# Stick-breaking attention with causal multiscale pooling, gated merge and final RMS norm

A Trainium2 kernel in Tile, and a series of changes to it. Each change is traced through the code, then its result is given.

The kernel takes the rows of `x` in reversed order, normalises and modulates them into `hT`, and multiplies by column tiles of `w_in`, with each fp32 operand split into a high and a low F32R part. Intermediate results (`u_d`, `v_d`, `sa_d`, `sb_d`, `pb_d`, `ga_d`) go through DRAM tiles. The pooling branch runs in pool `pb`. The attention loop in pool `at` steps over 64 units of head pair, head and query block pair, and interleaves score rows, transposes, products with V and pieces of the remaining projections, while the last phase in pool `fin` merges both branches and applies `w_out`. Semaphores come from the tracked accesses of each tile, a tile of a full tag waits for the release of an earlier one, and matmuls and transposes issued while `pinned[0]` is true keep program order.

## The reference

~~~python
import jax, jax.numpy as jnp
from jax import lax
import numpy as np
D_MODEL = 1024
BATCH = 1
SEQ = 1024
DEPTH = 1
N_HEADS = 16
HEAD_DIM = D_MODEL // N_HEADS
D_ATTN = N_HEADS * HEAD_DIM
BLOCK_Q = 128
SB_SCALE = HEAD_DIM ** -0.5
POOL_WINDOWS = (2, 4, 8, 16)
N_POOL_GROUPS = len(POOL_WINDOWS)
D_POOL = D_MODEL
POOL_GROUP_DIM = D_POOL // N_POOL_GROUPS
SPLITS = (D_ATTN, D_ATTN, D_ATTN, D_ATTN, D_POOL, D_POOL, D_MODEL, D_MODEL)
IN_COLS = sum(SPLITS)
EPS = 1e-6
kernel_name = "hybrid_stickbreak_pool_block"
def rms_norm(x, gain):
    xf = x.astype(jnp.float32)
    y = xf * lax.rsqrt(jnp.mean(xf * xf, axis=-1, keepdims=True) + EPS)
    return (y * gain.astype(jnp.float32)).astype(x.dtype)
def stick_breaking_attention(q, k, v):
    S = q.shape[2]
    outs = []
    for i in range(S // BLOCK_Q):
        q0, q1 = i * BLOCK_Q, (i + 1) * BLOCK_Q
        qb = q[:, :, q0:q1]
        kb = k[:, :, :q1]
        vb = v[:, :, :q1]
        z = jnp.einsum('bhqd,bhkd->bhqk', qb, kb).astype(jnp.float32) * SB_SCALE
        q_pos = jnp.arange(q0, q1)[:, None]
        k_pos = jnp.arange(q1)[None, :]
        mask = k_pos < q_pos
        log_1m_beta = jnp.where(mask, -jax.nn.softplus(z), 0.0)
        suffix = lax.cumsum(log_1m_beta, axis=3, reverse=True) - log_1m_beta
        w = jnp.where(mask, jnp.exp(jax.nn.log_sigmoid(z) + suffix), 0.0)
        outs.append(jnp.einsum('bhqk,bhkd->bhqd', w.astype(vb.dtype), vb))
    return jnp.concatenate(outs, axis=2)
def multiscale_causal_pool(u, pool_w, pool_scale):
    B, S, _ = u.shape
    uf = u.astype(jnp.float32)
    pos_count = jnp.arange(S) + 1
    diffs = []
    for g, win in enumerate(POOL_WINDOWS):
        ug = uf[:, :, g * POOL_GROUP_DIM:(g + 1) * POOL_GROUP_DIM]
        cs = jnp.cumsum(ug, axis=1)
        cs_shift = jnp.pad(cs, ((0, 0), (win, 0), (0, 0)))[:, :S]
        count = jnp.minimum(pos_count, win).astype(jnp.float32)[None, :, None]
        diffs.append((cs - cs_shift) / count - ug)
    d = jnp.stack(diffs, axis=2).astype(u.dtype)
    mixed = jnp.einsum('bsgc,gcd->bsgd', d, pool_w).reshape(B, S, D_POOL)
    return mixed * pool_scale
def hybrid_layer(x, c, norm_gain, w_ada, b_ada, w_in, pool_w, pool_scale,
                 w_branch_a, w_branch_b, w_out):
    B, S, D = x.shape
    mod = jax.nn.silu(c) @ w_ada + b_ada
    shift, scale, gate = jnp.split(mod, 3, axis=-1)
    h = rms_norm(x, norm_gain) * (1.0 + scale[:, None, :]) + shift[:, None, :]
    proj = h @ w_in
    offs = np.cumsum(SPLITS)[:-1].tolist()
    q, k, v, z_a, u, z_b, m_a, m_b = jnp.split(proj, offs, axis=-1)
    to_heads = lambda t: t.reshape(B, S, N_HEADS, HEAD_DIM).transpose(0, 2, 1, 3)
    attn = stick_breaking_attention(to_heads(q), to_heads(k), to_heads(v))
    attn = attn.transpose(0, 2, 1, 3).reshape(B, S, D_ATTN)
    p_a = (attn * jax.nn.silu(z_a)) @ w_branch_a
    pooled = multiscale_causal_pool(u, pool_w, pool_scale)
    p_b = (pooled * jax.nn.silu(z_b)) @ w_branch_b
    merged = jax.nn.sigmoid(m_a) * p_a + jax.nn.sigmoid(m_b) * p_b
    out = merged @ w_out
    return x + gate[:, None, :] * out
def setup_inputs(seed: int = 0) -> dict:
    key = jax.random.key(seed)
    ks = jax.random.split(key, 13)
    f32 = jnp.float32
    nrm = lambda k, shape, s: jax.random.normal(k, shape, f32) * s
    return {
        "x": nrm(ks[0], (BATCH, SEQ, D_MODEL), 1.0),
        "c": nrm(ks[1], (BATCH, D_MODEL), 1.0),
        "norm_gain": 1.0 + nrm(ks[2], (DEPTH, D_MODEL), 0.05),
        "w_ada": nrm(ks[3], (DEPTH, D_MODEL, 3 * D_MODEL), 0.5 * D_MODEL ** -0.5),
        "b_ada": nrm(ks[4], (DEPTH, 3 * D_MODEL), 0.01),
        "w_in": nrm(ks[5], (DEPTH, D_MODEL, IN_COLS), D_MODEL ** -0.5),
        "pool_w": nrm(ks[6], (DEPTH, N_POOL_GROUPS, POOL_GROUP_DIM, POOL_GROUP_DIM), POOL_GROUP_DIM ** -0.5),
        "pool_scale": 1.0 + nrm(ks[7], (DEPTH, D_POOL), 0.1),
        "w_branch_a": nrm(ks[8], (DEPTH, D_ATTN, D_MODEL), D_ATTN ** -0.5),
        "w_branch_b": nrm(ks[9], (DEPTH, D_POOL, D_MODEL), D_POOL ** -0.5),
        "w_out": nrm(ks[10], (DEPTH, D_MODEL, D_MODEL), D_MODEL ** -0.5),
        "final_gain": 1.0 + nrm(ks[11], (D_MODEL,), 0.05),
    }
def reference(x, c, norm_gain, w_ada, b_ada, w_in, pool_w, pool_scale,
              w_branch_a, w_branch_b, w_out, final_gain):
    for l in range(DEPTH):
        x = hybrid_layer(x, c, norm_gain[l], w_ada[l], b_ada[l], w_in[l], pool_w[l],
                         pool_scale[l], w_branch_a[l], w_branch_b[l], w_out[l])
    return rms_norm(x, final_gain)
_drawn_inputs = setup_inputs
def setup_inputs(seed=0):
    import zlib
    import numpy as np
    out = dict(_drawn_inputs(seed))
    spreads = {}
    factors = {'norm_gain': 5.294, 'b_ada': 8.0, 'pool_scale': 5.329}
    for name, (base, spread) in spreads.items():
        noise = np.random.default_rng([zlib.crc32(name.encode()), seed]).standard_normal(out[name].shape)
        drawn = base * np.exp(spread * noise) if base else spread * noise
        out[name] = __import__('jax').numpy.asarray(drawn.astype(out[name].dtype))
    for name, factor in factors.items():
        out[name] = (out[name] * factor).astype(out[name].dtype)
    return out
~~~

## The kernel

This version passes the check below.

~~~python
from contextlib import ExitStack
from itertools import cycle
import concourse.bass as bass
import concourse.tile as tile
from concourse import mybir
from concourse._compat import with_exitstack
from concourse.masks import make_identity
F32 = mybir.dt.float32
F32R = mybir.dt.float32r
AF = mybir.ActivationFunctionType
ALU = mybir.AluOpType
PSUM = bass.MemoryType.PSUM
P = 128
D = 1024
S = 1024
KB = D // P
NP = 8
QUANTA = (70,) * 8
GATES = (0, 1, 2, 1, 2, 1, 1, 2)
HT_ORDER = ((0, 0), (0, 2), (1, 0), (1, 2), (0, 1), (0, 3), (1, 1), (1, 3))
LEAD = {0: 3, 1: 3, 2: 3, 3: 3}
NBE = (4, 4)
SHARE = (7,) * 8
DEPTH = 2
FIRST = (32, 30)
Z_TAGS = ("z",)
BANKS = {"pj": 2, "z": 3, "av": 1, "tr": 2}
NWT = 4
PLAIN = 8
LO_V = (1, 1, 1, 1, 1, 1, 1, 0)
LO_PB = (1, 1, 1, 1, 1, 1, 2, 2)
HD = 64
BUSY = (6, 3, 3, 3, 6, 2, 0, 2)
EPS = 1e-6
WINDOWS = (2, 4, 8, 16)
CQ, CK, CV, CZA, CU, CZB, CMA, CMB = (8 * i for i in range(8))
@with_exitstack
def block_kernel(ctx, tc, a, out):
    nc = tc.nc
    v, act, gp = nc.vector, nc.scalar, nc.gpsimd
    def pool(name, **kw):
        return tc.tile_pool(name=name, bufs=1, reuse_waits="tile", **kw)
    const = ctx.enter_context(pool("const"))
    big = ctx.enter_context(pool("big"))
    wts = ctx.enter_context(pool("wts"))
    dram = ctx.enter_context(tc.tile_pool(name="dram", bufs=1, space=bass.MemoryType.DRAM))
    psp = ctx.enter_context(tc.tile_pool(name="psp", bufs=2, space=PSUM))
    def bank(tag, name):
        return psp.tile([P, 512], F32, tag=tag, bufs=BANKS[tag], name=name)
    ga_d = dram.tile([NP, P, S], F32, name="ga_d")
    sa_d = dram.tile([KB, P, S], F32, name="sa_d")
    g_d = dram.tile([1, D], F32, name="g_d")
    v_d = dram.tile([NP, P, 8, 4 * HD], F32, name="v_d")
    sb_d = dram.tile([KB, P, S], F32, name="sb_d")
    pb_d = dram.tile([KB, P, S], F32, name="pb_d")
    u_d = dram.tile([KB, P, S], F32, name="u_d")
    wl_d = dram.tile([5 * KB, P, D], F32, name="wl_d")
    ident = const.tile([P, P], F32, name="ident")
    make_identity(nc, ident)
    ones = const.tile([P, P], F32, name="ones")
    gp.memset(ones, 1.0)
    mhalf = const.tile([P, 8], F32, name="mhalf")
    gp.memset(mhalf, -0.5)
    vecs = const.tile([P, 40], F32, name="vecs")
    nc.sync.dma_start(vecs, a["vecs"])
    c_v, gain_v, psc_v = vecs[:, 0:8], vecs[:, 8:16], vecs[:, 16:24]
    bada_v = vecs[:, 24:40]
    pinned = [False]
    def order(op):
        def issue(*args, **kw):
            ins = op(*args, **kw)
            if pinned[0]:
                tc.keep_in_program_order(ins)
        return issue
    mm = order(nc.tensor.matmul)
    def transpose(dst, src):
        order(nc.tensor.transpose)(dst, src, ident)
    def split(src, shape, pl, tag, bufs, hi_eng, lo_eng, name):
        hl = pl.tile([shape[0], 2] + list(shape[1:]), F32R, tag=tag, bufs=bufs, name=name)
        hi, lo = hl[:, 0], hl[:, 1]
        copy_to(hi_eng, hi, src)
        lo_eng.tensor_tensor(lo, src, hi.bitcast(F32), op=ALU.subtract)
        return hi, lo
    def copy_to(eng, dst, src):
        if eng is act:
            act.copy(dst, src)
        elif eng is gp:
            gp.tensor_scalar(dst, src, 1.0, 0.0, op0=ALU.mult, op1=ALU.add)
        else:
            v.tensor_copy(dst, src)
    def load_w(src, name, hi_eng, lo_eng):
        raw = wts.tile([P, KB, P], F32, tag="raw", bufs=2, name=name + "_raw")
        nc.sync.dma_start(raw.rearrange("p k c -> p (k c)"), src)
        return split(raw, [P, KB, P], wts, "whl", 2, hi_eng, lo_eng, name)
    tiles = []
    gates = [c + j for j in range(KB) for c in (CMA, CMB)]
    for p in range(NP):
        tiles += [CK + p, CQ + p] + [gates.pop(0) for _ in range(GATES[p])] + [CZA + p]
    tiles += gates
    early_lo = iter(range(PLAIN, len(tiles)))
    def make_lo(pl, n):
        for _ in range(n):
            i = next(early_lo)
            raw = pl.tile([P, D], F32, tag="lraw", bufs=3, name=f"l{i}_raw")
            nc.sync.dma_start(raw, a["w_in"][tiles[i]])
            hi = pl.tile([P, D], F32R, tag="lhi", bufs=1, name=f"l{i}_hi")
            act.copy(hi, raw)
            v.tensor_sub(raw.bitcast(F32R), raw, hi.bitcast(F32))
            nc.sync.dma_start(wl_d[i], raw)
    def load_parts(i, name):
        if i < PLAIN:
            return load_w(a["w_in"][tiles[i]], name, act, gp)
        raw = wts.tile([P, KB, P], F32, tag="raw", bufs=2, name=name + "_raw")
        nc.sync.dma_start(raw.rearrange("p k c -> p (k c)"), a["w_in"][tiles[i]])
        hl = wts.tile([P, 2, KB, P], F32R, tag="whl", bufs=2, name=name)
        nc.sync.dma_start(hl[:, 1].rearrange("p k c -> p (k c)").bitcast(F32), wl_d[i])
        act.copy(hl[:, 0], raw)
        return hl[:, 0], hl[:, 1]
    def mm3(ps, whl, mhl, kbs, mov, first=True, last=True):
        (wh, wl), (mh, ml) = whl, mhl
        n = len(kbs)
        for i, kb in enumerate(kbs):
            for j, (w, m) in enumerate(((wh, mh), (wh, ml), (wl, mh))):
                mm(
                    ps, w[:, kb], mov(m, kb),
                    start=first and i == 0 and j == 0, stop=last and i == n - 1 and j == 2,
                )
    hT = big.tile([P, 2, KB, S], F32R, tag="hm", bufs=1, name="hT")
    h_hi, h_lo = hT[:, 0], hT[:, 1]
    def hmov(sh):
        return lambda m, kb: m[:, kb, sh * 512:sh * 512 + 512]
    def project(ct, name, use, he, le):
        whl = load_w(a["w_in"][ct], name, he, le)
        for sh in range(2):
            ps = bank("pj", f"{name}_{sh}")
            mm3(ps, whl, (h_hi, h_lo), range(KB), hmov(sh))
            use(sh, ps)
    def sigmoid_out(pl, bufs, dst, name):
        def use(sh, ps):
            sg = pl.tile([P, 512], F32, tag="sg", bufs=bufs, name=f"{name}_sg{sh}")
            act.activation(sg, ps, AF.Sigmoid)
            act.dma_start(dst[:, sh * 512:sh * 512 + 512], sg)
        return use
    def copy_out(pl, bufs, dst, name):
        def use(sh, ps):
            sg = pl.tile([P, 512], F32, tag="sg", bufs=bufs, name=f"{name}_sg{sh}")
            act.copy(sg, ps)
            act.dma_start(dst[:, sh * 512:sh * 512 + 512], sg)
        return use
    early = ExitStack()
    first = early.enter_context(pool("first"))
    with pool("init") as init:
        sig = const.tile([P, 8], F32, name="csig")
        act.activation(sig, c_v, AF.Sigmoid)
        sc = const.tile([P, 8], F32, name="csilu")
        v.tensor_mul(sc, c_v, sig)
        affb = const.tile([P, 8], F32, name="affb")
        v.scalar_tensor_tensor(affb, bada_v[:, 8:16], 1.0, gain_v, ALU.add, ALU.mult)
        mod = [init.tile([P, 2], F32, name=f"mod{kb}") for kb in range(KB)]
        xs = [init.tile([P, D], F32, name=f"x{sb}") for sb in range(4)]
        def load(dst, src):
            tc.keep_in_program_order(nc.sync.dma_start(dst, src))
        def load_x(sb):
            if sb in (4, 6):
                pr = init.tile([P, 2, D], F32, tag="wa", bufs=3, name=f"x{sb}")
                xs.extend([pr[:, 0], pr[:, 1]])
            load(xs[sb], a["x"][sb * P:(sb + 1) * P, :])
        def norm_x(sb):
            st = init.tile([P, 4], F32, tag="st", bufs=4, name=f"st{sb}")
            junk = init.tile([P, D], F32, tag="junk", bufs=1, name=f"junk{sb}")
            act.activation(junk, xs[sb], AF.Square, accum_out=st[:, 0:1])
            gp.tensor_scalar(st[:, 1:2], st[:, 0:1], 1.0 / D, EPS, op0=ALU.mult, op1=ALU.add)
            gp.tensor_tensor(st[:, 2:3], st[:, 1:2], mhalf[:, 0:1], op=ALU.pow)
            v.tensor_scalar_mul(xs[sb], xs[sb], st[:, 2:3])
        was = {}
        def load_mod(kb, parts=1):
            was[kb] = init.tile([P, KB, 2 * P], F32, tag="wa", bufs=3, name=f"wa{kb}")
            n = KB // parts
            for i in range(parts):
                load(was[kb][:, i * n:i * n + n].rearrange("p k c -> p (k c)"), a["w_mod"][kb][:, i * n * 2 * P:(i + 1) * n * 2 * P])
        def modulation(kb):
            if kb == KB:
                return
            wa = was.pop(kb)
            acc = init.tile([P, 2 * P], F32, tag="acc", bufs=2, name=f"acc{kb}")
            v.tensor_scalar_mul(acc, wa[:, 0], sc[:, 0:1])
            for k in range(1, KB):
                v.scalar_tensor_tensor(acc, wa[:, k], sc[:, k:k + 1], acc, ALU.mult, ALU.add)
            mps = bank("av", f"mps{kb}")
            for i in range(2):
                mm(mps[:, i:i + 1], acc[:, i * P:(i + 1) * P], ones[:, 0:1], start=True, stop=True)
            order(act.activation)(mod[kb][:, 0:1], mps[:, 0:1], AF.Identity, bias=bada_v[:, kb:kb + 1])
            order(act.activation)(mod[kb][:, 1:2], mps[:, 1:2], AF.Identity, bias=affb[:, kb:kb + 1], scale=gain_v[:, kb:kb + 1])
        def busy(n, mov=ident):
            for _ in range(n):
                mm(accs[NA - 1][:, :P], ones, mov, start=True, stop=True)
        xts = {}
        def turn_x(sh, kb):
            pt = xts[sh, kb] = bank("tr", f"xt{sh}_{kb}")
            for i in range(4):
                transpose(pt[:, i * P:(i + 1) * P], xs[4 * sh + i][:, kb * P:(kb + 1) * P])
                if (sh, kb) == (0, 0) and i < 3:
                    busy(BUSY[1 + i])
        def make_h(sh, kb, lo_eng):
            hf = init.tile([P, 512], F32, tag="hf", bufs=3, name=f"hf{sh}_{kb}")
            order(act.activation)(hf, xts.pop((sh, kb)), AF.Identity, bias=mod[kb][:, 0:1], scale=mod[kb][:, 1:2])
            sl = slice(sh * 512, sh * 512 + 512)
            order(act.copy)(h_hi[:, kb, sl], hf)
            lo_eng.tensor_sub(h_lo[:, kb, sl], hf, h_hi[:, kb, sl].bitcast(F32))
        NA = 6
        tags = ("pj", "pj", "z", "z", "z", "tr")
        def first_w(i):
            raw = wts.tile([P, KB, P], F32, tag="raw", bufs=2, name=f"wu{i}_raw")
            load(raw.rearrange("p k c -> p (k c)"), a["w_in"][CU + i])
            pl, tag, n = (first, "whl0", NA) if i < NA else (wts, "whl", 2)
            hl = pl.tile([P, 2, KB, P], F32R, tag=tag, bufs=n, name=f"wu{i}")
            order(act.copy)(hl[:, 0], raw)
            gp.tensor_sub(hl[:, 1], raw, hl[:, 0].bitcast(F32))
            return hl[:, 0], hl[:, 1]
        use = [copy_out(first, 3, u_d[i], f"u{i}") for i in range(KB)]
        load_mod(0, 2)
        for sb in range(4):
            load_x(sb)
            norm_x(sb)
        whl, accs = [], [bank(t, f"ua{i}") for i, t in enumerate(tags)]
        h = (h_hi, h_lo)
        pinned[0] = True
        for kb in range(KB + 1):
            kp, sl = kb - 1, slice(0, 512)
            for kind in ("wm" if kb == 0 else "mw"):
                if kind == "m" and kb + 1 < KB:
                    load_mod(kb + 1)
                if kind == "w" and kb < NA:
                    whl.append(first_w(kb))
            todo = [(i, k) for i in range(min(kb, NA)) for k in range(0 if i == kp else kp, kb)]
            for n, (i, k) in enumerate(todo):
                if n == 1:
                    modulation(kb)
                    if kb == 2:
                        busy(BUSY[6])
                mm(accs[i], whl[i][0][:, k], h_hi[:, k, sl], start=k == 0, stop=False)
                mm(accs[i], whl[i][1][:, k], h_hi[:, k, sl], start=False, stop=False)
            if len(todo) < 2:
                if kb < 2:
                    busy(BUSY[4 * kb], was[0][:, 0, :P] if kb == 0 else ident)
                modulation(kb)
            for i, k in todo:
                mm(accs[i], whl[i][0][:, k], h_lo[:, k, sl], start=False, stop=k == KB - 1)
            if kb < KB:
                if kb == 0:
                    turn_x(0, 0)
                make_h(0, kb, gp)
                if kb + 1 < KB:
                    turn_x(0, kb + 1)
                if kb < 2:
                    busy(BUSY[5 + 2 * kb])
        pinned[0] = False
        for i in range(NA, KB):
            whl.append(first_w(i))
        for sb in range(4, 8):
            load_x(sb)
        for i in range(NA):
            use[i](0, accs[i])
        for sb in range(4, 8):
            norm_x(sb)
        for i in range(NA, KB):
            ps = bank("pj", f"u{i}_0")
            mm3(ps, whl[i], h, range(KB), hmov(0))
            use[i](0, ps)
        for kb in range(KB):
            turn_x(1, kb)
            make_h(1, kb, v)
    with pool("vp") as vp:
        def load_wv(hf, k2):
            raw = wts.tile([P, 2, 512], F32, tag="raw", bufs=2, name=f"wv{hf}_{k2}_raw")
            nc.sync.dma_start(raw.rearrange("p k c -> p (k c)"), a["w_v"][hf, k2])
            return split(raw, [P, 2, 512], vp, "wv", 6, act, v, f"wv{hf}_{k2}")
        wv = [[load_wv(0, k2) for k2 in range(4)]]
        for i in reversed(range(KB)):
            ps = bank("pj", f"u{i}_1")
            mm3(ps, whl[i], h, range(KB), hmov(1))
            use[i](1, ps)
            make_lo(vp, 1)
        for hf in range(2):
            if hf == 0:
                wv.append([load_wv(1, k2) for k2 in range(4)])
            for sb in range(8):
                ss = slice(sb * P, (sb + 1) * P)
                ps = bank("pj", f"v{sb}_{hf}")
                for kb in range(KB):
                    hh, hl = h_hi[:, kb, ss], h_lo[:, kb, ss]
                    wh, wl = (w[:, kb % 2] for w in wv[hf][kb // 2])
                    for n, (l, w) in enumerate(((hh, wh), (hh, wl), (hl, wh))):
                        mm(ps, l, w, start=kb == 0 and n == 0, stop=kb == KB - 1 and n == 2)
                vo = vp.tile([P, 8, 2, HD], F32R, tag="vo", bufs=3, name=f"vo{sb}_{hf}")
                pv = ps.rearrange("p (h d) -> p h d", d=HD)
                act.copy(vo[:, :, 0], pv)
                v.tensor_sub(vo[:, :, 1], pv, vo[:, :, 0].bitcast(F32))
                nc.sync.dma_start(
                    v_d[4 * hf:4 * hf + 4, :, sb].rearrange("n p c -> p n c"),
                    vo.rearrange("p (n h) i d -> p n (h i d)", h=2).bitcast(F32),
                )
                make_lo(vp, LO_V[sb])
    early.close()
    with pool("pb") as pb:
        invn = pb.tile([P, 16], F32, name="invn")
        for j in range(16):
            gp.memset(invn[:, j:j + 1], 1.0 / (16 - j))
        gb = pb.tile([P, 2, KB, S], F32R, name="gb")
        for g, win in enumerate(WINDOWS):
            dhl = []
            for cb in range(2):
                j = 2 * g + cb
                u = pb.tile([P, S + 16], F32, tag="u", bufs=2, name=f"u{j}")
                v.memset(u[:, S:], 0.0)
                nc.sync.dma_start(u[:, :S], u_d[j])
                cur, n, step = u, S + 16, 1
                while step < win:
                    nxt = pb.tile([P, S + 16], F32, tag="win", bufs=2, name=f"win{j}_{step}")
                    n -= step
                    v.tensor_add(nxt[:, :n], cur[:, :n], cur[:, step:step + n])
                    cur, step = nxt, 2 * step
                t0 = S - win + 1
                d = pb.tile([P, S], F32, tag="win", bufs=2, name=f"d{j}")
                v.scalar_tensor_tensor(d[:, :t0], cur[:, :t0], 1.0 / win, u[:, :t0], ALU.mult, ALU.subtract)
                tl = pb.tile([P, 16], F32, tag="tl", bufs=2, name=f"tl{j}")
                v.tensor_mul(tl[:, :win - 1], cur[:, t0:S], invn[:, 16 - win + 1:])
                v.tensor_sub(d[:, t0:], tl[:, :win - 1], u[:, t0:S])
                dhl.append(split(d, [P, S], pb, "dhl", 3, v, v, f"dhl{j}"))
            praw = wts.tile([P, 2, 256], F32, tag="raw", bufs=2, name=f"praw{g}")
            nc.sync.dma_start(praw, a["pool_w"][g].rearrange("(k p) d -> p k d", p=P))
            ph, pl_ = split(praw, [P, 2, 256], pb, "phl", 1, v, v, f"phl{g}")
            for ob in range(2):
                j = 2 * g + ob
                zs = [pb.tile([P, 512], F32, tag="zs", bufs=3, name=f"zs{j}_{sh}") for sh in range(2)]
                def silu(sh, ps):
                    act.activation(zs[sh], ps, AF.Sigmoid)
                    v.tensor_mul(zs[sh], ps, zs[sh])
                project(CZB + j, f"wzb{j}", silu, v, gp)
                for sh in range(2):
                    sl = slice(sh * 512, sh * 512 + 512)
                    ps = bank("tr", f"pool{j}_{sh}")
                    for cb in range(2):
                        (dh, dl) = dhl[cb]
                        oc = slice(ob * P, ob * P + P)
                        for i, (w, m) in enumerate(((ph, dh), (ph, dl), (pl_, dh))):
                            mm(ps, w[:, cb, oc], m[:, sl], start=cb == 0 and i == 0, stop=cb == 1 and i == 2)
                    z = zs[sh]
                    v.scalar_tensor_tensor(z, ps, psc_v[:, j:j + 1], z, ALU.mult, ALU.mult)
                    act.copy(gb[:, 0, j, sl], z)
                    v.tensor_sub(gb[:, 1, j, sl], z, gb[:, 0, j, sl].bitcast(F32))
        gacc, bg = (pb.tile([P, S + 16], F32, tag="u", bufs=2, name=n)[:, :D] for n in ("gacc", "bg"))
        nc.sync.dma_start(bg, a["b_gate"].broadcast_to([P, D]))
        for j in range(KB):
            sm = [pb.tile([P, 512], F32, tag="zs", bufs=3, name=f"sm{j}_{sh}") for sh in range(2)]
            whl = load_w(a["w_branch_b"][j], f"wb{j}", v, gp)
            wg = wts.tile([P, D], F32, tag="raw", bufs=2, name=f"wg{j}")
            nc.sync.dma_start(wg, a["w_gate"][j * P:(j + 1) * P, :])
            if j == 0:
                v.tensor_scalar_mul(gacc, wg, sc[:, 0:1])
            else:
                v.scalar_tensor_tensor(gacc, wg, sc[:, j:j + 1], gacc, ALU.mult, ALU.add)
            for sh in range(2):
                ps = bank("pj", f"pb{j}_{sh}")
                mm3(ps, whl, (gb[:, 0], gb[:, 1]), range(KB), hmov(sh))
                act.copy(sm[sh], ps)
                nc.sync.dma_start(pb_d[j][:, sh * 512:sh * 512 + 512], sm[sh])
            make_lo(pb, LO_PB[j])
        for hf in range(2):
            sl = slice(hf * 512, hf * 512 + 512)
            ps = bank("z", f"gate{hf}")
            mm(ps, ones, gacc[:, sl], start=True, stop=True)
            v.tensor_add(bg[:, sl], ps, bg[:, sl])
        nc.sync.dma_start(g_d, bg[0:1, :])
    logits = ExitStack()
    atz = logits.enter_context(pool("atz", side="right"))
    with pool("at") as at:
        pair = {}
        klz = [atz.tile([P, 2, S], F32R, name=f"kl{i}") for i in range(2)]
        for t_ in klz:
            for h in range(2):
                gp.memset(t_[64 * (1 - h):64 * (1 - h) + 64, h].bitcast(F32), 0.0)
        def pair_tiles(p, use):
            def tile_(tag, shape, dt=F32R, pl=atz):
                return pl.tile([P] + shape, dt, tag=tag, bufs=2, name=f"{tag}_{p}")
            if use is use_k:
                pair[p] = dict(kh=tile_("kh", [2, S]), kl=klz[p % 2])
            elif use is use_q:
                pair[p]["q"] = [tile_(f"q{h}", [S]) for h in range(2)]
            elif use is use_za:
                pair[p].update(vv=tile_("vv", [8, 2, 2, HD], pl=at), za=tile_("za", [S], F32, at))
        def half(h):
            return slice(64 * h, 64 * h + 64)
        def use_q(p, sh, ps):
            qs, sl = pair[p]["q"], slice(sh * 512, sh * 512 + 512)
            for h in range(2):
                r, o = half(h), half(1 - h)
                act.copy(qs[h][r, sl], ps[r])
                v.tensor_sub(qs[h][o, sl], ps[r], qs[h][r, sl].bitcast(F32))
        def use_k(p, sh, ps):
            kh, kl, sl = pair[p]["kh"], pair[p]["kl"], slice(sh * 512, sh * 512 + 512)
            for h in range(2):
                r, o = half(h), half(1 - h)
                act.copy(kh[r, h, sl], ps[r])
                v.tensor_sub(kl[r, h, sl], ps[r], kh[r, h, sl].bitcast(F32))
                act.dma_start(kh[o, h, sl].bitcast(F32), kh[r, h, sl].bitcast(F32))
        def load_v(p):
            nc.sync.dma_start(pair[p]["vv"].rearrange("p b h i d -> p (b h i d)").bitcast(F32), v_d[p].rearrange("p b c -> p (b c)"))
        def use_za(p, sh, ps):
            z = pair[p]["za"][:, sh * 512:sh * 512 + 512]
            act.activation(z, ps, AF.Sigmoid)
            v.tensor_mul(z, ps, z)
        def projections():
            todo = []
            gates = [(c + j, j, d_) for j in range(KB) for c, d_ in ((CMA, sa_d), (CMB, sb_d))]
            for p in range(NP):
                todo += [(CK + p, p, use_k), (CQ + p, p, use_q)]
                todo += [gates.pop(0) for _ in range(GATES[p])]
                todo.append((CZA + p, p, use_za))
            todo += gates
            ws = {}
            def load(i):
                if i < len(todo) and i not in ws:
                    ct = todo[i][0]
                    assert ct == tiles[i]
                    ws[i] = load_parts(i, f"w{ct}_{i}")
            for i, (ct, p, use) in enumerate(todo):
                load(i)
                load(i + 1)
                pair_tiles(p, use)
                if use is use_za:
                    load_v(p)
                gate = use not in (use_k, use_q, use_za)
                if gate:
                    out_ = sigmoid_out(wts, 1, use[p], f"m{ct}")
                for sh in range(2):
                    ps = bank("pj", f"p{ct}_{sh}")
                    for kb in range(KB):
                        wh, wl = ws[i]
                        for n, (w, m) in enumerate(((wh, h_hi), (wh, h_lo), (wl, h_hi))):
                            mm(ps, w[:, kb], m[:, kb, sh * 512:sh * 512 + 512], start=kb == 0 and n == 0, stop=kb == KB - 1 and n == 2)
                        if kb < KB - 1:
                            yield (ct, sh, kb)
                    if gate:
                        out_(sh, ps)
                    else:
                        use(p, sh, ps)
                    yield (ct, sh, KB - 1)
                del ws[i]
        def load_ga(sh, ps):
            ga = []
            for p in ps:
                r_ = fing.tile([P, 512], F32, tag="gr", bufs=3, name=f"gr{sh}_{p}")
                (act if sh == 0 else nc.sync).dma_start(r_, ga_d[p][:, sh * 512:sh * 512 + 512])
                g_ = fing.tile([P, 2, 512], F32R, tag="ga", bufs=12, name=f"ga{sh}_{p}")
                act.copy(g_[:, 0], r_)
                v.tensor_sub(g_[:, 1], r_, g_[:, 0].bitcast(F32))
                ga.append(g_)
            return ga
        unit_rows = {}
        z_tags = cycle(Z_TAGS)
        def z_items(u):
            p, h, t = u
            st = pair[p]
            rows = unit_rows[u] = []
            for qb in (2 * t, 2 * t + 1):
                n0 = qb * P
                W = S - n0
                om = atz.tile([P, S], F32, tag="om", bufs=2, name=f"om{p}_{h}_{qb}")
                g = t // 2
                be = at.tile([P, S - 512 * g], F32, tag=f"be{g}", bufs=NBE[g], name=f"be{p}_{h}_{qb}")
                nch = (W + 511) // 512
                b0 = 0
                for i in range(nch):
                    n = -(-((W - b0) // P) // (nch - i)) * P
                    zp = bank(next(z_tags), f"z{p}_{h}_{qb}_{i}")
                    ks, qsl = slice(n0 + b0, n0 + b0 + n), slice(n0, n0 + P)
                    mm(zp[:, :n], st["q"][h][:, qsl], st["kh"][:, h, ks], start=True, stop=False)
                    mm(zp[:, :n], st["q"][h][:, qsl], st["kl"][:, h, ks], start=False, stop=True)
                    act.activation(om[:, b0:b0 + n], zp[:, :n], AF.Sigmoid, scale=-0.125)
                    act.activation(be[:, b0:b0 + n], zp[:, :n], AF.Sigmoid, scale=0.125)
                    b0 += n
                    if i == 0:
                        for tl, fill in ((om, 1.0), (be, 0.0)):
                            gp.affine_select(out=tl[:, :P], in_=tl[:, :P], pattern=[[1, P]], compare_op=ALU.is_gt, fill=fill, base=0, channel_multiplier=-1)
                    if i == nch - 1:
                        v.tensor_tensor_scan(om[:, :W], om[:, :W], om[:, :W], 1.0, ALU.mult, ALU.min)
                        v.tensor_mul(be[:, 1:W], be[:, 1:W], om[:, :W - 1])
                        rows.append(be)
                    yield
        def turn(u, kp):
            p, h, t = u
            rows, k0 = unit_rows[u], 2 * t
            pt = bank("tr", f"wt{p}_{h}_{t}_{kp}")
            blocks, off = [], 0
            for kb in (2 * kp, 2 * kp + 1):
                qn = min(2, kb - k0 + 1)
                for i in range(qn):
                    col = (kb - k0 - i) * P
                    transpose(pt[:, off + i * P:off + (i + 1) * P], rows[i][:, col:col + P])
                blocks.append((kb, off, qn * P))
                off += qn * P
            wt = at.tile([P, 2, 512], F32R, tag="wt", bufs=NWT, name=f"wt{p}_{h}_{t}_{kp}")
            act.copy(wt[:, 0, :off], pt[:, :off])
            v.tensor_sub(wt[:, 1, :off], pt[:, :off], wt[:, 0, :off].bitcast(F32))
            return wt, blocks if kp > t else blocks[::-1]
        def product(u, kp, wt, blocks):
            p, h, t = u
            vv = pair[p]["vv"]
            if kp == t:
                i = units.index(u) % 2
                avs[u] = av_bank[:, 256 * i:256 * i + 256]
            for j, (kb, o, n) in enumerate(blocks):
                for i in range(2):
                    mm(
                        avs[u][:, :n], vv[:, kb, h].rearrange("p a d -> p (a d)"), wt[:, i, o:o + n],
                        start=kp == t and j == 0 and i == 0, stop=kp == 3 and j == 1 and i == 1,
                    )
        def finish(u):
            p, h, t = u
            del unit_rows[u]
            av, r = avs.pop(u), half(h)
            if h == 0:
                both[t] = at.tile([P, 256], F32, tag="tp", bufs=3, name=f"tp{p}_{t}")
            tp = both[t]
            act.copy(tp[r], av[64:128])
            v.tensor_add(tp[r], av[0:64], tp[r])
            if h == 1:
                sl = slice(t * 256, t * 256 + 256)
                gp.tensor_mul(tp, tp, pair[p]["za"][:, sl])
                nc.sync.dma_start(ga_d[p][:, sl], tp)
            if (h, t) == HT_ORDER[-1]:
                del pair[p]
        avs = {}
        av_bank = bank("av", "avs")
        both = {}
        units = [(p, h, t) for p in range(NP) for h, t in HT_ORDER]
        ahead = {}
        for i, u in enumerate(units):
            ahead.setdefault(i - LEAD[u[2]], []).append(u)
        proj = projections()
        def fill(n):
            for _ in range(n):
                if next(proj, None) is None:
                    return
        def n_z(u):
            return 4 if u[2] < 2 else 2
        chunks = [(u, kp) for u in units for kp in range(u[2], 4)]
        turned_ = []
        def turn_next():
            c = len(turned_)
            if c < len(chunks):
                turned_.append(turn(*chunks[c]))
        def av_items(u):
            c = chunks.index((u, u[2]))
            for kp in range(u[2], 4):
                turn_next()
                yield
                product(u, kp, *turned_[c])
                turned_[c] = None
                c += 1
                if kp == 3:
                    finish(u)
                yield
        def first_items():
            for _ in range(DEPTH):
                turn_next()
                yield
        def step(zus, i, quanta):
            gens = [(z_items(zu), n_z(zu)) for zu in zus]
            if i == -1:
                gens.append((first_items(), DEPTH))
            if i >= 0:
                gens.append((av_items(units[i]), 2 * (4 - units[i][2])))
            order = sorted(((k + 0.5) / n, j) for j, (g, n) in enumerate(gens) for k in range(n))
            done = 0
            for k, (_, j) in enumerate(order):
                next(gens[j][0])
                upto = quanta * (k + 1) // len(order)
                fill(upto - done)
                done = upto
            for g, _ in gens:
                assert next(g, None) is None
        fill(FIRST[0])
        pinned[0] = True
        early_ = sorted(s_ for s_ in ahead if s_ < 0)
        for n, s_ in enumerate(early_):
            step(ahead[s_], s_, FIRST[1] * (n + 1) // len(early_) - FIRST[1] * n // len(early_))
        for p in range(NP):
            used = 0
            for k in range(8):
                upto = QUANTA[p] * sum(SHARE[:k + 1]) // sum(SHARE)
                step(ahead.get(p * 8 + k, []), p * 8 + k, upto - used)
                used = upto
                if p * 8 + k == max(ahead):
                    logits.close()
                    fing = ctx.enter_context(pool("fing", side="right"))
                    ga = load_ga(0, range(NP - 1))
        pinned[0] = False
    with pool("fin") as fin:
        def load_wo(kb):
            wr = fin.tile([P, D], F32, tag="wor", bufs=2, name=f"wor{kb}")
            nc.sync.dma_start(wr, a["w_out"][kb * P:(kb + 1) * P, :])
            act.copy(wo[:, 0, kb], wr)
            v.tensor_sub(wo[:, 1, kb], wr, wo[:, 0, kb].bitcast(F32))
        ga += load_ga(0, [NP - 1])
        fill(10000)
        bg = fin.tile([P, D], F32, name="bg")
        nc.sync.dma_start(bg, g_d.broadcast_to([P, D]))
        fg = fin.tile([P, D], F32, name="fg")
        nc.sync.dma_start(fg, a["final_gain"].broadcast_to([P, D]))
        wo = big.tile([P, 2, KB, D], F32R, tag="hm", bufs=1, name="wo")
        for sh in range(2):
            sl = slice(sh * 512, sh * 512 + 512)
            ms = []
            for j in range(KB):
                whl = load_w(a["w_branch_a"][j], f"wa{sh}_{j}", act, v)
                s_ = fin.tile([P, 512], F32, tag="s_", bufs=2, name=f"s{sh}_{j}")
                nc.sync.dma_start(s_, sa_d[j][:, sl])
                m_ = fin.tile([P, 512], F32, tag="m_", bufs=2, name=f"m{sh}_{j}")
                nc.sync.dma_start(m_, sb_d[j][:, sl])
                b_ = fin.tile([P, 512], F32, tag="b_", bufs=2, name=f"b{sh}_{j}")
                nc.sync.dma_start(b_, pb_d[j][:, sl])
                v.tensor_mul(m_, m_, b_)
                ps = bank("pj", f"pa{sh}_{j}")
                n = 0
                for p in range(NP):
                    for w, m in ((whl[0], ga[p][:, 0]), (whl[0], ga[p][:, 1]), (whl[1], ga[p][:, 0])):
                        mm(ps, w[:, p], m, start=n == 0, stop=n == 23)
                        n += 1
                v.tensor_mul(s_, ps, s_)
                v.tensor_add(m_, m_, s_)
                ms.append(split(m_, [P, 512], fin, "mhl", 8, v, v, f"mhl{sh}_{j}"))
                if sh == 0:
                    load_wo(j)
            if sh == 0:
                ga = load_ga(1, range(NP))
            for i in range(4):
                sb = 4 * sh + i
                ss = slice(i * P, (i + 1) * P)
                y = fin.tile([P, D], F32, tag="y", bufs=2, name=f"y{sb}")
                nc.sync.dma_start(y, a["x"][sb * P:(sb + 1) * P, :])
                q = fin.tile([P, 8], F32, tag="qq", bufs=2, name=f"qq{sb}")
                edges = (0, 512, 768, 1024) if sb == 7 else (0, 512, 1024)
                pieces = [slice(b0, b1) for b0, b1 in zip(edges, edges[1:])]
                for c_, cl in enumerate(pieces):
                    w_ = cl.stop - cl.start
                    ps = bank(("z", "tr")[c_ % 2], f"o{sb}_{c_}")[:, :w_]
                    n = 0
                    for kb in range(KB):
                        mh, ml = ms[kb][0][:, ss], ms[kb][1][:, ss]
                        for l, w in ((mh, wo[:, 0, kb, cl]), (mh, wo[:, 1, kb, cl]), (ml, wo[:, 0, kb, cl])):
                            mm(ps, l, w, start=n == 0, stop=n == 23)
                            n += 1
                    t_ = fin.tile([P, 512], F32, tag="t_", bufs=2, name=f"t{sb}_{c_}")[:, :w_]
                    v.tensor_mul(t_, ps, bg[:, cl])
                    v.tensor_add(y[:, cl], y[:, cl], t_)
                    act.activation(t_, y[:, cl], AF.Square, accum_out=q[:, c_:c_ + 1])
                    if c_ == 0:
                        gp.tensor_scalar(q[:, 3:4], q[:, 0:1], 1.0 / D, EPS, op0=ALU.mult, op1=ALU.add)
                    else:
                        v.scalar_tensor_tensor(q[:, 3 + c_:4 + c_], q[:, c_:c_ + 1], 1.0 / D, q[:, 2 + c_:3 + c_], ALU.mult, ALU.add)
                    if sb == 7:
                        (gp if c_ == 0 else v).tensor_mul(y[:, cl], y[:, cl], fg[:, cl])
                gp.tensor_tensor(q[:, 7:8], q[:, 2 + len(pieces):3 + len(pieces)], mhalf[:, 0:1], op=ALU.pow)
                for hf in range(2):
                    cl = slice(hf * 512, hf * 512 + 512)
                    o_ = out[sb * P:(sb + 1) * P, cl]
                    if sb < 7:
                        v.scalar_tensor_tensor(y[:, cl], y[:, cl], q[:, 7:8], fg[:, cl], ALU.mult, ALU.mult)
                        nc.sync.dma_start(o_, y[:, cl])
                    elif hf == 0:
                        act.mul(y[:, cl], y[:, cl], q[:, 7:8])
                        act.dma_start(o_, y[:, cl])
                    else:
                        v.tensor_scalar_mul(y[:, cl], y[:, cl], q[:, 7:8])
                        nc.sync.dma_start(o_, y[:, cl])
def kernel(x, c, norm_gain, w_ada, b_ada, w_in, pool_w, pool_scale,
           w_branch_a, w_branch_b, w_out, final_gain):
    import numpy as np
    import concourse.bacc as bacc
    from concourse.bass_utils import run_bass_kernel_spmd
    def cols(t):
        return np.asarray(t).reshape(-1, P).T
    def col_tiles(w):
        w = np.asarray(w)
        k, n = w.shape
        t = w.reshape(k // P, P, n // P, P).transpose(2, 1, 0, 3)
        return np.ascontiguousarray(t).reshape(n // P, P, k)
    b = np.asarray(b_ada)[0]
    wm = np.asarray(w_ada)[0]
    w_mod = wm[:, :2 * D].reshape(KB, P, 2, KB, P).transpose(3, 1, 0, 2, 4)
    b_mod = cols(b[:2 * D])
    w_v = np.asarray(w_in)[0][:, 2 * D:3 * D].reshape(4, 2, P, 2, 512).transpose(3, 0, 2, 1, 4)
    arrays = {
        "x": np.ascontiguousarray(np.asarray(x)[0, ::-1]),
        "vecs": np.ascontiguousarray(np.concatenate(
            [cols(np.asarray(c)[0]), cols(np.asarray(norm_gain)[0]), cols(np.asarray(pool_scale)[0]), b_mod], axis=1)),
        "b_gate": np.ascontiguousarray(b[2 * D:][None]),
        "final_gain": np.ascontiguousarray(np.asarray(final_gain)[None]),
        "w_mod": np.ascontiguousarray(w_mod).reshape(KB, P, 2 * D),
        "w_gate": np.ascontiguousarray(wm[:, 2 * D:]),
        "w_in": col_tiles(np.asarray(w_in)[0]),
        "w_v": np.ascontiguousarray(w_v).reshape(2, 4, P, D),
        "pool_w": np.ascontiguousarray(np.asarray(pool_w)[0]),
        "w_branch_a": col_tiles(np.asarray(w_branch_a)[0]),
        "w_branch_b": col_tiles(np.asarray(w_branch_b)[0]),
        "w_out": np.ascontiguousarray(np.asarray(w_out)[0]),
    }
    nc = bacc.Bacc("TRN2", target_bir_lowering=False, num_devices=1, dynamic_dma_scratch_size=2048)
    aps = {k: nc.dram_tensor(f"in_{k}", t.shape, F32, kind="ExternalInput").ap() for k, t in arrays.items()}
    out = nc.dram_tensor("out_y", (S, D), F32, kind="ExternalOutput").ap()
    with tile.TileContext(nc, schedule_with_timeline_sim=True) as tc:
        block_kernel(tc, aps, out)
    r = run_bass_kernel_spmd(nc, [{f"in_{k}": t for k, t in arrays.items()}], core_ids=[0])
    y = np.asarray(r.results[0]["out_y"])
    return np.ascontiguousarray(y[::-1])[None]
~~~

## The check

Each version is built for the chip and then run in the instruction-level simulator with its race detector on. The run must end, and the outputs must be finite and agree with the reference within bounds. A version can fail by a data race (a PSUM bank conflict among them), a semaphore race, a deadlock, NaN or inf, wrong values, a read of memory that it has not written, or a refusal by the build. The simulator fills memory that was never written with NaN and refuses most reads of bytes that still belong to an earlier tile. Tile gives a tile its slot at its first write; tiles of one tag take their slots in the order in which the code first writes them, while other ready work may be reordered; a deadlock over slots is found when the kernel is built.

## Change 1, to the kernel above

~~~diff
--- before.py
+++ after.py
@@ -466,7 +466,7 @@
             for qb in (2 * t, 2 * t + 1):
                 n0 = qb * P
                 W = S - n0
-                om = atz.tile([P, S], F32, tag="om", bufs=2, name=f"om{p}_{h}_{qb}")
+                om = at.tile([P, S], F32, tag="om", bufs=2, name=f"om{p}_{h}_{qb}")
                 g = t // 2
                 be = at.tile([P, S - 512 * g], F32, tag=f"be{g}", bufs=NBE[g], name=f"be{p}_{h}_{qb}")
                 nch = (W + 511) // 512
~~~

The `om` rows of `z_items` are taken from the pool `at` instead of the right-side pool `atz`, with the same tag and two slots. Two things are to be checked: whether `at`, larger by two `om` rows, fits in SBUF beside `atz` and later `fing`, and whether `fing`, opened after `logits.close()`, writes only bytes whose earlier `atz` or `om` readers are done.

Per partition, `at` holds `vv` 16 KiB, `za` 8, `be0` 16, `be1` 8, `wt` 16 and `tp` 3, together 67 KiB. Two 4 KiB `om` rows raise it to 75 and lower `atz` from 56 to 48, so the pair still sums to 123. `fing` takes 6 KiB for `gr` and 48 for `ga`, which with `at` is 129. In the passing kernel `pb` alone takes 130.4 KiB (`gb` 64, `dhl` 24, `lraw` 12 and the rest) beside the same `const`, `big` and `wts`. Both sums are smaller, so the pools fit.

`max(ahead)` is 60, since unit 63 leads by 3, so every `z_items` generator has run before `logits.close()`. By then `fill` has asked for 595 quanta, beyond the 544 that end with `CZA + 7`, so no later projection touches `kh`, `kl`, `q0` or `q1`. A `fing` write waits for the release of any `atz` tile under it, and a release depends on all accessors. `om` lies in `at`, which stays open through units 61 to 63, so `fing` cannot cover it.

Verdict: it passes the check.

Result: the version passed the check.

## Change 2, to the kernel above

~~~diff
--- before.py
+++ after.py
@@ -24,12 +24,14 @@
 DEPTH = 2
 FIRST = (32, 30)
 Z_TAGS = ("z",)
-BANKS = {"pj": 2, "z": 3, "av": 1, "tr": 2}
+BANKS = {"pj": 2, "z": 2, "av": 2, "tr": 2}
 NWT = 4
-PLAIN = 8
-LO_V = (1, 1, 1, 1, 1, 1, 1, 0)
-LO_PB = (1, 1, 1, 1, 1, 1, 2, 2)
+PLAIN = 12
+LO_V = (0, 1, 0, 1, 0, 1, 0, 1)
+LO_PB = (1, 1, 1, 1, 2, 2, 2, 2)
+DIFFS = {1: 0, 4: 1, 7: 2, 10: 3, 13: 4}
 HD = 64
+KM = 6
 BUSY = (6, 3, 3, 3, 6, 2, 0, 2)
 EPS = 1e-6
 WINDOWS = (2, 4, 8, 16)
@@ -101,7 +103,7 @@
     def make_lo(pl, n):
         for _ in range(n):
             i = next(early_lo)
-            raw = pl.tile([P, D], F32, tag="lraw", bufs=3, name=f"l{i}_raw")
+            raw = pl.tile([P, D], F32, tag="lraw", bufs=2, name=f"l{i}_raw")
             nc.sync.dma_start(raw, a["w_in"][tiles[i]])
             hi = pl.tile([P, D], F32R, tag="lhi", bufs=1, name=f"l{i}_hi")
             act.copy(hi, raw)
~~~

One PSUM bank moves from tag `z` to `av`, the early low-part schedule is retuned through `PLAIN`, `LO_V` and `LO_PB`, `lraw` drops to two slots, and two unused constants appear. Two things are to be checked: whether all `accs` banks named by `tags` can be held at once under the new `BANKS`, and whether the `make_lo` calls write every `wl_d` tile that `load_parts` reads.

`tags` gives the six `accs` two `pj`, three `z` and one `tr` bank, while `BANKS["z"]` is now 2. `todo` admits `i` below `kb`, so `accs[2]` is first written at `kb` 3, `accs[3]` at 4 and `accs[4]` at 5. Each accumulator closes with `stop=k == KB - 1` at `kb` 8 and is read by `use[i](0, accs[i])` after the loop.

The loop runs with `pinned[0] = True`, so the matmuls keep program order, and by the Trainium skill's "TensorE: Matmul & The Clock Gate" they start and complete in that order. The first matmul into `accs[4]` needs a `z` slot, and `accs[2]` and `accs[3]` hold both. A slot returns after its `copy_out` read, which needs the matmuls of `kb` 8, and those stand behind the blocked matmul. The circle is closed, and the extra `av` bank belongs to another tag.

The low parts balance: `tiles` has 40 entries, `PLAIN` leaves 28, and `make_lo` writes 8 in the `u` loop, 2 × 4 by `LO_V` and 12 by `LO_PB`. The build ends in a deadlock over `z`.

Verdict: it deadlocks.

Result: the version deadlocked.

~~~text
DeadlockException: Deadlock detected!
Tile ua4_148 (needed by I-407, InstMatmult from kernel.py::73) is waiting for a slot of tag 'z' of pool 'psp' (bufs=2); all of that tag's slots are held by ua2_146, ua3_147.
Tile u6_0_605 (needed by I-606, InstMatmult from kernel.py::73) is waiting for a slot of tag 'pj' of pool 'psp' (bufs=2); all of that tag's slots are held by ua0_144, ua1_145.
Tile wv0_2_raw_747 (needed by I-748, InstDMACopy from kernel.py::278) is waiting for a slot of tag 'raw' of pool 'wts' (bufs=2); all of that tag's slots are held by wv0_0_raw_737, wv0_1_raw_742.
If the tiles on a line above must be live at the same time, raise bufs= for their tag or give some of them another tag.
  line 715, in kernel: with tile.TileContext(nc, schedule_with_timeline_sim=True) as tc:
~~~

## Change 3, on top of change 1

~~~diff
--- before.py
+++ after.py
@@ -372,23 +372,22 @@
             mm(ps, ones, gacc[:, sl], start=True, stop=True)
             v.tensor_add(bg[:, sl], ps, bg[:, sl])
         nc.sync.dma_start(g_d, bg[0:1, :])
-    logits = ExitStack()
-    atz = logits.enter_context(pool("atz", side="right"))
+    keep = ctx.enter_context(pool("keep"))
     with pool("at") as at:
         pair = {}
-        klz = [atz.tile([P, 2, S], F32R, name=f"kl{i}") for i in range(2)]
+        klz = [at.tile([P, 2, S], F32R, name=f"kl{i}") for i in range(2)]
         for t_ in klz:
             for h in range(2):
                 gp.memset(t_[64 * (1 - h):64 * (1 - h) + 64, h].bitcast(F32), 0.0)
         def pair_tiles(p, use):
-            def tile_(tag, shape, dt=F32R, pl=atz):
-                return pl.tile([P] + shape, dt, tag=tag, bufs=2, name=f"{tag}_{p}")
+            def tile_(tag, shape, dt=F32R):
+                return at.tile([P] + shape, dt, tag=tag, bufs=2, name=f"{tag}_{p}")
             if use is use_k:
                 pair[p] = dict(kh=tile_("kh", [2, S]), kl=klz[p % 2])
             elif use is use_q:
                 pair[p]["q"] = [tile_(f"q{h}", [S]) for h in range(2)]
             elif use is use_za:
-                pair[p].update(vv=tile_("vv", [8, 2, 2, HD], pl=at), za=tile_("za", [S], F32, at))
+                pair[p].update(vv=tile_("vv", [8, 2, 2, HD]), za=tile_("za", [S], F32))
         def half(h):
             return slice(64 * h, 64 * h + 64)
         def use_q(p, sh, ps):
@@ -447,16 +446,6 @@
                         use(p, sh, ps)
                     yield (ct, sh, KB - 1)
                 del ws[i]
-        def load_ga(sh, ps):
-            ga = []
-            for p in ps:
-                r_ = fing.tile([P, 512], F32, tag="gr", bufs=3, name=f"gr{sh}_{p}")
-                (act if sh == 0 else nc.sync).dma_start(r_, ga_d[p][:, sh * 512:sh * 512 + 512])
-                g_ = fing.tile([P, 2, 512], F32R, tag="ga", bufs=12, name=f"ga{sh}_{p}")
-                act.copy(g_[:, 0], r_)
-                v.tensor_sub(g_[:, 1], r_, g_[:, 0].bitcast(F32))
-                ga.append(g_)
-            return ga
         unit_rows = {}
         z_tags = cycle(Z_TAGS)
         def z_items(u):
@@ -592,18 +581,27 @@
                 upto = QUANTA[p] * sum(SHARE[:k + 1]) // sum(SHARE)
                 step(ahead.get(p * 8 + k, []), p * 8 + k, upto - used)
                 used = upto
-                if p * 8 + k == max(ahead):
-                    logits.close()
-                    fing = ctx.enter_context(pool("fing", side="right"))
-                    ga = load_ga(0, range(NP - 1))
         pinned[0] = False
     with pool("fin") as fin:
+        NK = 20
+        def k4(shape, name, dt=F32):
+            return fin.tile(shape, dt, tag="k4", bufs=NK, name=name)
+        def load_ga(sh):
+            ga = []
+            for p in range(NP):
+                r_ = keep.tile([P, 512], F32, tag="gr", bufs=3, name=f"gr{sh}_{p}")
+                (act if sh == 0 else nc.sync).dma_start(r_, ga_d[p][:, sh * 512:sh * 512 + 512])
+                g_ = k4([P, 2, 512], f"ga{sh}_{p}", F32R)
+                act.copy(g_[:, 0], r_)
+                v.tensor_sub(g_[:, 1], r_, g_[:, 0].bitcast(F32))
+                ga.append(g_)
+            return ga
         def load_wo(kb):
             wr = fin.tile([P, D], F32, tag="wor", bufs=2, name=f"wor{kb}")
             nc.sync.dma_start(wr, a["w_out"][kb * P:(kb + 1) * P, :])
             act.copy(wo[:, 0, kb], wr)
             v.tensor_sub(wo[:, 1, kb], wr, wo[:, 0, kb].bitcast(F32))
-        ga += load_ga(0, [NP - 1])
+        ga = load_ga(0)
         fill(10000)
         bg = fin.tile([P, D], F32, name="bg")
         nc.sync.dma_start(bg, g_d.broadcast_to([P, D]))
@@ -630,11 +628,11 @@
                         n += 1
                 v.tensor_mul(s_, ps, s_)
                 v.tensor_add(m_, m_, s_)
-                ms.append(split(m_, [P, 512], fin, "mhl", 8, v, v, f"mhl{sh}_{j}"))
+                ms.append(split(m_, [P, 512], fin, "k4", NK, v, v, f"mhl{sh}_{j}"))
                 if sh == 0:
                     load_wo(j)
             if sh == 0:
-                ga = load_ga(1, range(NP))
+                ga = load_ga(1)
             for i in range(4):
                 sb = 4 * sh + i
                 ss = slice(i * P, (i + 1) * P)
~~~

The pools `atz` and `fing` are dropped: attention tiles move into `at`, `gr` into a new pool `keep`, and all `ga` and `mhl` tiles share tag `k4` in `fin`, loaded after attention. Two things are to be checked: whether the twenty `k4` slots serve both halves' tiles in first-write order without a circular wait, and whether the enlarged `at` and `fin` each fit in SBUF beside `keep`.

Tag `k4` is first written in the order eight `ga0` tiles, eight `mhl0`, eight `ga1`, eight `mhl1`. The first sixteen and `ga1_0` to `ga1_3` fill the twenty slots. `ga1_4` to `ga1_7` need `ga0` slots, last read by the `pa0_7` matmuls, which use no `ga1` tile. Once all `ga0` slots are back, eight `mhl0` and eight `ga1` are live, so `mhl1_0` to `mhl1_3` take the four free slots. `mhl1_4` to `mhl1_7` need `mhl0` slots, last read by the output matmuls of `sh` 0. Those precede the `sh` 1 loop and need `mhl0` and `wo`, whose slot waits only for the accesses of `hT`, all traced earlier. Every wait points backwards, so there is no circle. `fill` has asked for 622 quanta when `at` closes, beyond the 544 that end with `CZA + 7`, so `fill(10000)` touches no tile of `at`.

`at` grows from 75 KiB by 16 for `kl`, 16 for `kh` and 16 for the two `q` tags together, to 123; with `keep` at 6 that is 129. `fin` holds `k4` 80, `wor` 8, `y` 8, six items of 4 and a small `qq`, about 120.1, or 126.1 with `keep`. `pb` at 130.4 fits beside the same `const`, `big` and `wts` in the version it starts from, so both fit.

Verdict: it passes the check.

Result: the version passed the check.

## Change 4, to the kernel above

~~~diff
--- before.py
+++ after.py
@@ -24,12 +24,14 @@
 DEPTH = 2
 FIRST = (32, 30)
 Z_TAGS = ("z",)
-BANKS = {"pj": 2, "z": 3, "av": 1, "tr": 2}
+BANKS = {"pj": 2, "z": 2, "av": 2, "tr": 2}
 NWT = 4
-PLAIN = 8
-LO_V = (1, 1, 1, 1, 1, 1, 1, 0)
-LO_PB = (1, 1, 1, 1, 1, 1, 2, 2)
+PLAIN = 12
+LO_V = (0, 1, 0, 1, 0, 1, 0, 1)
+LO_PB = (1, 1, 1, 1, 2, 2, 2, 2)
+DIFFS = {1: 0, 4: 1, 7: 2, 10: 3, 13: 4}
 HD = 64
+KM = 6
 BUSY = (6, 3, 3, 3, 6, 2, 0, 2)
 EPS = 1e-6
 WINDOWS = (2, 4, 8, 16)
@@ -101,7 +103,7 @@
     def make_lo(pl, n):
         for _ in range(n):
             i = next(early_lo)
-            raw = pl.tile([P, D], F32, tag="lraw", bufs=3, name=f"l{i}_raw")
+            raw = pl.tile([P, D], F32, tag="lraw", bufs=2, name=f"l{i}_raw")
             nc.sync.dma_start(raw, a["w_in"][tiles[i]])
             hi = pl.tile([P, D], F32R, tag="lhi", bufs=1, name=f"l{i}_hi")
             act.copy(hi, raw)
@@ -148,7 +150,7 @@
             act.dma_start(dst[:, sh * 512:sh * 512 + 512], sg)
         return use
     early = ExitStack()
-    first = early.enter_context(pool("first"))
+    first = early.enter_context(pool("first", side="right"))
     with pool("init") as init:
         sig = const.tile([P, 8], F32, name="csig")
         act.activation(sig, c_v, AF.Sigmoid)
@@ -162,7 +164,7 @@
             tc.keep_in_program_order(nc.sync.dma_start(dst, src))
         def load_x(sb):
             if sb in (4, 6):
-                pr = init.tile([P, 2, D], F32, tag="wa", bufs=3, name=f"x{sb}")
+                pr = init.tile([P, 2, D], F32, tag="wa", bufs=5, name=f"x{sb}")
                 xs.extend([pr[:, 0], pr[:, 1]])
             load(xs[sb], a["x"][sb * P:(sb + 1) * P, :])
         def norm_x(sb):
~~~

PSUM banks and the low-part schedule are retuned, `lraw` drops to two slots, `first` moves to the right side, and `load_x` asks for five `wa` slots. Two things are to be checked: whether all `accs` banks named by `tags` can be held at once under the new `BANKS`, and whether `load_mod` and `load_x` request tag `wa` with slot counts that agree.

`tags` asks for three `z` banks and `BANKS["z"]` is 2. Under the pinned order the first matmul into `accs[4]` at `kb` 5 would need a slot that `accs[2]` and `accs[3]` keep until after their closing matmuls at `kb` 8, a circular wait. Slots, however, are given at first writes when the schedule is made, on leaving `tile.TileContext`. While `block_kernel` is traced, `bank(t, f"ua{i}")` only records a tile, so this fault does not stop the tracing.

`load_mod` takes its tile from `init` with `tag="wa", bufs=3`; `load_mod(0, 2)` and the `kb` loop make eight such requests. `load_x(0)` to `load_x(3)` skip the branch `if sb in (4, 6)`. After the loop `load_x(4)` enters it and asks the same pool for `tag="wa", bufs=5`. Tiles of one tag share one set of `bufs` slots, so a tag has a single count, and 3 and 5 contradict each other.

That contradiction stands in the `init.tile` call itself, during tracing. The build is refused there, before any scheduling could meet the `z` shortage.

Verdict: the build refuses it.

Result: the version was refused by the build.

~~~text
AssertionError: In a pool, same tags must have the same bufs, align_bytes and offset, but bufs 5 != 3 or align_bytes 32 != 32 or offset None != None for wa
  line 716, in kernel: block_kernel(tc, aps, out)
  line 263, in block_kernel: load_x(sb)
  line 167, in load_x: pr = init.tile([P, 2, D], F32, tag="wa", bufs=5, name=f"x{sb}")
~~~
